# A change to a kernel

A Trainium2 kernel in raw Bass. Each change is traced through the code before it is run; then its result is given, and at the end why.

## The inputs

From the reference program:

~~~python
D_MODEL = 1024
BATCH = 1
SEQ = 256
DEPTH = 2
LRU_WIDTH = 512
LRU_BLOCKS = 8
LRU_BLOCK = LRU_WIDTH // LRU_BLOCKS
LRU_C = 8.0
CONV_WIDTH = 4
RWKV_HEADS = 8
RWKV_HEAD = 64
RWKV_WIDTH = RWKV_HEADS * RWKV_HEAD
W_LORA = 64
A_LORA = 64
G_LORA = 128
LN_X_EPS = 1e-5 * RWKV_HEAD
MLSTM_HEADS = 8
MLSTM_HEAD = 128
MLSTM_WIDTH = MLSTM_HEADS * MLSTM_HEAD
MLSTM_CHUNK = 128
D_FF = 2816
N_EXPERTS = 8
TOP_K = 2
EXPERT_BLOCK = 256
RMS_EPS = 1e-6
EVEN_IN = 2 * LRU_WIDTH + 3 * RWKV_WIDTH + W_LORA + A_LORA + G_LORA
ODD_IN = 2 * MLSTM_WIDTH + 2 * MLSTM_HEADS
kernel_name = 'hybrid_rglru_rwkv7_mlstm_moe'
~~~

The reference program's inputs, by name, type and shape:

~~~text
x: float32 [1, 256, 1024]
l0_norm_mix: float32 [1024]
l0_w_in: float32 [1024, 2816]
l0_conv_w: float32 [4, 512]
l0_conv_b: float32 [512]
l0_gate_a_w: float32 [8, 64, 64]
l0_gate_a_b: float32 [512]
l0_gate_x_w: float32 [8, 64, 64]
l0_gate_x_b: float32 [512]
l0_lru_lambda: float32 [512]
l0_shift_mu: float32 [1792]
l0_w0: float32 [512]
l0_w_up: float32 [64, 512]
l0_a0: float32 [512]
l0_a_up: float32 [64, 512]
l0_g_up: float32 [128, 512]
l0_k_k: float32 [512]
l0_k_a: float32 [512]
l0_r_k: float32 [8, 64]
l0_ln_x_w: float32 [512]
l0_ln_x_b: float32 [512]
l0_w_out: float32 [1024, 1024]
l0_norm_ffn: float32 [1024]
l0_ffn_w1: float32 [1024, 2816]
l0_ffn_w3: float32 [1024, 2816]
l0_ffn_w2: float32 [2816, 1024]
l1_norm_mix: float32 [1024]
l1_w_in: float32 [1024, 2064]
l1_conv_w: float32 [4, 1024]
l1_conv_b: float32 [1024]
l1_wq: float32 [8, 128, 128]
l1_wk: float32 [8, 128, 128]
l1_wv: float32 [8, 128, 128]
l1_ig_b: float32 [8]
l1_fg_b: float32 [8]
l1_mh_norm_w: float32 [1024]
l1_w_out: float32 [1024, 1024]
l1_norm_ffn: float32 [1024]
l1_router: float32 [1024, 8]
l1_moe_w1: float32 [8, 1024, 2816]
l1_moe_w3: float32 [8, 1024, 2816]
l1_moe_w2: float32 [8, 2816, 1024]
final_norm: float32 [1024]
~~~

## The kernel

This version passes the check below. Parts that the changes do not touch are left out, as marked.

~~~python
from contextlib import ExitStack
import numpy as np
import concourse.bass as bass
from concourse import mybir
ALU = mybir.AluOpType
ACT = mybir.ActivationFunctionType
AX = mybir.AxisListType
F32 = mybir.dt.float32
I32 = mybir.dt.int32
U32 = mybir.dt.uint32
U8 = mybir.dt.uint8
P = 128
T = 256
D = 1024
KD = D // P
CH = T // P
F = 2816
NF = F // P
RS = NF // 2
NPAIR = NF // 2
ND = KD // 2
NPROD = 7
STARTS = 7
P1, P6, P5, P7, P4, P2, P3 = range(1, NPROD + 1)
E = 8
HD = 64
L = 64
NC = T // L
LV = 6
DECAY = float(np.exp(-0.5))
SLOTS = 96
PASSES = -(-T // SLOTS)
HALF = F // 2
QN = HALF // 4
NB = QN // 32
STAGES = 2 * E
UNITS = STAGES * KD
PAIRED = E * NB
USLOTS = 10
OVER_SLOTS = 6
DSLOTS = 8
OVER_PAIRS = 6
# ... lines 43 to 48 stand in the diff
for _name, _n in [("l0_norm_mix", 8), ("l0_conv_w", 16), ("l0_conv_b", 4), ("l0_gate_a_b", 4),
                  ("l0_gate_x_b", 4), ("l0_lru_lambda", 4), ("l0_shift_mu", 14), ("l0_w0", 4),
                  ("l0_a0", 4), ("l0_k_k", 4), ("l0_k_a", 4), ("l0_r_k", 4), ("l0_ln_x_w", 4),
                  ("l0_ln_x_b", 4), ("l0_norm_ffn", 8), ("l1_norm_mix", 8), ("l1_conv_w", 32),
                  ("l1_conv_b", 8), ("l1_mh_norm_w", 8), ("l1_norm_ffn", 8), ("moe_norm", 8)]:
    VECS[_name] = NV
    NV += _n
EPS, MEAN_D, ONES, BLK, IDENT, BLKM, SU, FLOOR, IOTA, ROWS = [2 * (i > 0) + P * (i - (i > 0)) for i in range(10)]
MASKS, LOW, EYE = ROWS + P, ROWS + 2 * P, ROWS + 2 * P + (LV - 1) * L
MEANS, PICK = EYE + L, EYE + L + 32
TOK, QUARTER, EVEN, ODD = [PICK + 32 + i for i in (0, 2, 4, 5)]
RANKS, FIRST_KEY, SHORT, CAPS = [PICK + 40 + E * i for i in range(4)]
ROWS_LAST = PICK + 40 + 4 * E
NCONST = ROWS_LAST + P
def constants():
    s, t = np.arange(P)[:, None], np.arange(P)[None, :]
    c = np.zeros((P, NCONST), np.float32)
    c[:, IDENT:IDENT + P] = s == t
    c[:, BLK:BLK + P] = s // HD == t // HD
    c[:, ONES:ONES + P] = 1.0
    c[:, MEAN_D:MEAN_D + P] = 1.0 / D
    c[:, BLKM:BLKM + P] = (s // HD == t // HD) / HD
    c[:, SU:SU + P] = s < t
    c[:, FLOOR:FLOOR + P] = np.where(s <= t, 0.0, 1000.0)
    c[:, IOTA:IOTA + P] = t
    c[:, ROWS:ROWS + P] = np.concatenate([np.arange(32), np.arange(64, 96), np.arange(32, 64), np.arange(32, 64)])
    c[:, ROWS_LAST:ROWS_LAST + P] = np.concatenate([np.arange(32), np.arange(64, 96), np.arange(32), np.arange(64, 96)])
# ... lines 76 to 82 stand in the diff
    c[:, TOK], c[:, TOK + 1] = p + 1, p + 1 + P
    c[:, QUARTER] = p // 32 - 4
    c[:, EVEN], c[:, ODD] = (p // 32) % 2 == 0, (p // 32) % 2 == 1
    c[:, EPS] = 1e-6
    c[:, EPS + 1] = 1e-5 * HD
    s, t = s % L, np.arange(L)[None, :]
    c[:, MASKS:MASKS + L] = s < t
    c[:, MASKS + L:MASKS + 2 * L] = s <= t
    c[:, EYE:EYE + L] = s == t
    low = np.zeros((P, LV, L), np.float32)
    for lv in range(LV):
        b = 1 << lv
        low[:, lv] = (s // (2 * b) == t // (2 * b)) & ((s // b) % 2 == 1) & ((t // b) % 2 == 0)
    c[:, LOW:LOW + (LV - 1) * L] = low[:, 1:].reshape(P, (LV - 1) * L)
    first = np.concatenate([(s // 2 == t // 2) & (s % 2 == 0) & (t % 2 == 1), low[:, 0] > 0], 1).astype(np.uint8)
    return c, first
def hybrid_rglru_rwkv7_mlstm_moe(nc, A, out):
    ctx = ExitStack()
    with ctx:
        def sb(name, shape, dt=F32):
            return ctx.enter_context(nc.sbuf_tensor(name, shape, dt))
        def sem(name):
            return ctx.enter_context(nc.semaphore(name))
        REG = RS * D
        W = sb("W", [P, 3 * REG + D])
        RA, RB, RC = 0, REG, 2 * REG
        x = sb("x", [P, KD, T])
        xn = sb("xn", [P, KD, T])
        SN = 12900
        SLOT9, PAIR4, PAIR5, PAIR6 = 12640, 8544, 10592, 6496
        S = sb("S", [P, SLOT9 + 8 * QN])
        cf = sb("cf", [P, NCONST])
        lm = sb("lm", [P, 2 * L], U8)
        vec = sb("vec", [P, NV])
        misc = sb("misc", [P, 96])
        rs = W[:, RC + RS * D:RC + RS * D + T]
        ps = ctx.enter_context(nc.psum_tensor("ps", [P, 8, 512], F32))
        def view(buf, start, pattern, /, **dims):
            n = 1
            for v in dims.values():
                n *= v
            return buf[:, start:start + n].rearrange(pattern, **dims)
        def col(name, j):
            return vec[:, VECS[name] + j:VECS[name] + j + 1]
        def con(at, rows=slice(0, P), n=P):
            return cf[rows, at:at + n]
        WIN_BLOCKS = [(20, 2), (12, 2), (14, 2), (8, 4), (0, 4), (16, 4), (4, 4)]
        win = []
        at = RA
        for j0, n in WIN_BLOCKS:
            win.append(view(W, at, "p (k n) -> p k n", k=KD, n=n * P))
            at += KD * n * P
        fill = view(S, 12640, "p (a n) -> p a n", a=3, n=P)
        wo0 = view(W, RC, "p (k n) -> p k n", k=KD, n=D)
        small0 = W[:, RC + KD * D:RC + KD * D + 2048]
        gate_a = view(small0, 0, "p (j n) -> p j n", j=4, n=P)
        gate_x = view(small0, 512, "p (j n) -> p j n", j=4, n=P)
        lora_up = view(small0, 1024, "p (j n) -> p j n", j=4, n=P)
# ... lines 141 to 220 left out
        sq2 = view(S, 2 * KD * SLOTS, "p (k t) -> p k t", k=KD, t=T)
# ... lines 222 to 236 left out
        xg = view(S, take(2 * KD * SLOTS), "p (r k s) -> p r k s", r=2, k=KD, s=SLOTS)
# ... lines 238 to 243 left out
        OH = view(S, take(CH * E * SLOTS), "p (c e s) -> p c e s", c=CH, e=E, s=SLOTS)
# ... lines 245 to 247 left out
        rowsel = S[:, at - CH * E * SLOTS:at - CH * E * SLOTS + E * SLOTS].rearrange("p (b s) -> p b s", s=32)
# ... lines 249 to 254 left out
        xg_over = view(W, UN * OVER_SLOTS, "p (e k s) -> p e k s", e=E, k=KD, s=SLOTS)
# ... lines 256 to 297 left out
        dve_seq, act_seq, filled = sem("dve_seq"), sem("act_seq"), sem("filled")
# ... lines 299 to 341 left out
        oh_done, ohg_done, sgt_done, sg_out = [sem(n) for n in ("oh_done", "ohg_done", "sgt_done", "sg_out")]
        m_u, m_silu, m_hid, m_ht, m_d, m_yout, m_sc, m_add, m_gather, m_xg = [sem(n) for n in
            ("m_u", "m_silu", "m_hid", "m_ht", "m_d", "m_yout", "m_sc", "m_add", "m_gather", "m_xg")]
# ... lines 345 to 375 left out
        def tiles(n, g):
            return (0, 2) if n == 0 and g // 2 in SMALL else (0, 1, 2)
# ... lines 378 to 411 left out
        def _(sp):
# ... lines 413 to 433 left out
            load2(0)
            for p in range(3, NPAIR):
                if p == 3:
                    sp.wait_ge(up_done, 2)
                else:
                    sp.wait_ge(prod, prods(p - 3, NPROD))
                load13(p)
            sp.wait_ge(prod, prods(8, NPROD))
            load2(1)
            sp.wait_ge(prod, prods(9, NPROD))
            load2(2)
            w = A["l1_w_in"].rearrange("(k p) n -> p k n", p=P)
            sp.wait_ge(prod, prods(NPAIR, NPROD))
            sp.dma_start(wxm, w[:, :, 0:D]).then_inc(in_xm, 16)
            sp.dma_start(wgt, A["wgt"].rearrange("p (k n) -> p k n", k=KD)).then_inc(in_rt, 16)
            sp.wait_ge(prod, prods(NPAIR + 1, NPROD))
            load2(3)
            sp.wait_ge(prod, prods(NPAIR + 2, NPROD))
            sp.dma_start(wqkv, A["wqkv"].rearrange("p (a h n) -> p a h n", a=3, h=8)).then_inc(in_qkv, 16)
            sp.wait_ge(prod, prods(NPAIR + 3, NPROD))
            sp.dma_start(wz, w[:, :, D:2 * D]).then_inc(in_z, 16)
            sp.dma_start(wrt, A["wrt"].rearrange("p (k e) -> p k e", k=KD)).then_inc(in_wrt, 16)
            sp.wait_ge(row_m, 1)
            sp.dma_start(m_rows, row[:, 2, :]).then_inc(in_m, 16)
            sp.wait_ge(in_m, IM0 + 16)
            for h in range(8):
                sp.dma_start(m_all[:, h, :], m_rows[h:h + 1, :].broadcast_to([P, T])).then_inc(in_m, 16)
            u13 = A["moe13"].rearrange("(u p) n -> u p n", p=P)
            u2 = A["moe2"].rearrange("(u p) n -> u p n", p=P)
            expert = {}
            def read_experts():
                for p in range(1, E):
                    expert[p] = sp.value_load(chosen_expert[0:1, p:p + 1], min_val=1, max_val=E - 1)
            def chosen_rows(src, p, i, n):
                at = sp.snap(expert[p] * n + i, min_val=n, max_val=E * n - 1)
                return src[bass.ds(at, 1)].rearrange("u p n -> (u p) n")
            def load_u(n, u):
                p, i = divmod(u, 2 * KD)
                src = chosen_rows(u13, p, i, 2 * KD) if p else u13[u]
                sp.dma_start(w13[unit_slot(n, u)], src.rearrange("p (w q n) -> p w q n", w=2, q=4)).then_inc(in_u[unit_slot(n, u)], 16)
            def load_d(n, v):
                p, i = divmod(v, NB)
                src = chosen_rows(u2, p, i, NB) if p else u2[v]
                sp.dma_start(w2t[pair_slot(n, v)], src).then_inc(in_d[pair_slot(n, v)], 16)
            def refill_unit(n, u):
                ahead = OVER_SLOTS if n else USLOTS
                if u + ahead < UNITS:
                    sp.wait_ge(m_u, UNITS * n + u + 1)
                    load_u(n, u + ahead)
            def refill_up(n, g):
                for k in range(KD):
                    refill_unit(n, g * KD + k)
            def refill_down(n, pair):
                ahead = OVER_PAIRS if n else DSLOTS
                if pair + ahead < PAIRED:
                    sp.wait_ge(m_d, PAIRED * n + pair + 1)
                    load_d(n, pair + ahead)
            def first_refills():
# ... lines 492 to 498 stand in the diff
                            if NB * e + p + DSLOTS < NB * (E - 1):
                                refill_down(0, NB * e + p)
                for pair in range(NB * (E - 1) - DSLOTS, PAIRED - DSLOTS):
                    refill_down(0, pair)
                sp.wait_ge(m_u, LAST + 1)
                sp.dma_start(wrow, A["wf"].broadcast_to([P, D])).then_inc(in_wf, 16)
            def refills(n):
                refill_up(n, 0)
                for e in range(E):
                    refill_up(n, 2 * e + 1)
                    for p in range(5):
                        refill_down(n, NB * e + p)
                    if e < E - 1:
                        refill_up(n, 2 * e + 2)
                    for p in range(5, NB):
                        refill_down(n, NB * e + p)
            load_u(0, 9)
            load_d(0, 3)
            sp.wait_ge(p1, 4)
            sp.dma_start(wo1, A["l1_w_out"].rearrange("(k p) n -> p k n", p=P)).then_inc(in_wo1, 16)
            sp.wait_ge(p1, 8)
            for i in (4, 5, 6, 7):
                load_u(0, i)
            sp.wait_ge(nd_done, 8)
            for i in range(4):
                load_u(0, i)
            load_d(0, 5)
            sp.wait_ge(wo1_part, WP0 + 1)
            load_u(0, 8)
            sp.wait_ge(wo1_part, WP0 + 2)
            load_d(0, 0)
            sp.wait_ge(y1_done, 8)
            load_d(0, 4)
            sp.wait_ge(wo_done, 8)
            load_d(0, 1)
            load_d(0, 2)
            sp.wait_ge(tk_done, 4)
            sp.wait_ge(mean_done, 4)
            load_d(0, 7)
            sp.wait_ge(flag_done, 1)
            over = sp.value_load(flag[0:1, 0:1], min_val=0, max_val=1)
            read_experts()
            first_refills()
            with sp.If(over != 0):
                sp.wait_ge(in_wf, WF0 + 16)
                for n in range(1, PASSES):
                    read_experts()
                    sp.wait_ge(m_u, UNITS * n)
                    for i in range(OVER_SLOTS):
                        load_u(n, i)
                    sp.wait_ge(m_d, NB * E * n)
                    for v in range(OVER_PAIRS):
                        load_d(n, v)
                    if n == 1:
                        sp.wait_ge(m_add, adds(1, 0))
                        sp.wait_ge(pool_io, 16 * CH)
                        for c in range(CH):
                            sp.dma_start(xback[:, c, :], x_rows[P * c:P * (c + 1), :]).then_inc(in_xr, 16)
# ... lines 557 to 596 left out
        def _(pe):
# ... lines 598 to 1021 left out
                if square:
                    pe.wait_ge(sq_done, 3 * KD + k + 1)
                    ins = mm(ps[g, 0, 0:T], con(MEANS, n=32), sq2[:, k, :], turn < 4, turn >= 12)
                else:
                    pe.wait_ge(res_done, 16 + max(k + 1, 2))
                    ins = mm(ps[g, 0, 0:T], wrt[:, k, :], x[:, k, :], turn < 4, turn >= 12)
            ins.then_inc(mean_done, 1)
            def tokens(i):
                for c in range(CH):
                    for k in range(4):
                        ins = nc.tensor.transpose(ps[:, 4 + 2 * i + c, k * P:(k + 1) * P], x[:, 4 * i + k, c * P:(c + 1) * P], con(IDENT))
                    ins.then_inc(tk_done, 1)
            tokens(0)
            pe.wait_ge(parts_out, 1)
            for c in range(CH):
                ins = mm(ps[:, 1, 16 * c:16 * c + 16], parts[:, c * P:(c + 1) * P], con(PICK, n=16), True, True)
            ins.then_inc(lg_done, 1)
            tokens(1)
            turning(3, 0, 2, True)
            pe.wait_ge(sel_done, 1)
            mm(ps[:, 0, 16:24], con(SU), rt[:, 12, :], True, True)
            mm(ps[:, 0, 24:32], con(ONES), rt[:, 12, :], True, False)
            mm(ps[:, 0, 24:32], con(SU), rt[:, 13, :], False, True).then_inc(pos_done, 1)
            pe.wait_ge(tk_out, 1)
            mm(ps[:, 4, 0:8], con(ONES), rt[:, 12, :], True, False)
            mm(ps[:, 4, 0:8], con(ONES), rt[:, 13, :], False, True).then_inc(count_done, 1)
            def gather_first(j):
                if j == 0:
                    pe.wait_ge(oh_done, 1)
                    pe.wait_ge(tk_out, 4)
                if j >= 2:
                    pe.wait_ge(m_xg, j - 1)
                for k in (2 * j, 2 * j + 1):
                    for c in range(CH):
                        ins = mm(ps[:, 6 + j % 2, (k % 2) * SLOTS:(k % 2 + 1) * SLOTS],
                                 xtok[:, c, k * P:(k + 1) * P], OH[:, c, 0, :], c == 0, c == 1)
                ins.then_inc(m_gather, 1)
            def gather(n, i):
                e0, e1 = GATHERS[i]
                pe.wait_ge(oh_done, 2 * n + (1 if i == 0 else 2))
                if n:
                    pe.wait_ge(xs_done, XS0 + 2 * CH)
                o, w = (e1 - e0) * SLOTS, KD * n * len(GATHERS)
                for k in range(KD):
                    if i == 0:
                        bank, at = k // 2, (k % 2) * o
                    else:
                        bank, at = 6 + k % 2, 0
                        if k >= 2:
                            pe.wait_ge(m_xg, xgs(n) + 4 + 8 * (i - 1) + k - 1)
                        elif i == 2:
                            pe.wait_ge(m_xg, xgs(n) + 12)
                        else:
                            pe.wait_ge(sg_out, sgs(n) + 3 + k)
                    for c in range(CH):
                        rows = xsc[:, c, :].rearrange("p (m k) -> p k m", k=KD)[:, k, :] if i else xsc[:, c, k * P:(k + 1) * P]
                        ins = mm(ps[:, bank, at:at + o], rows,
                                 OH[:, c, e0:e1, :].rearrange("p e s -> p (e s)"), c == 0, c == 1)
                    if i or k % 2:
# ... lines 1081 to 1086 stand in the diff
                ins.then_inc(rr_done, 1)
            def scatter_matrices(n):
                pe.wait_ge(ohg_done, n + 1)
                if n == 0:
                    for c in range(CH):
                        ins = nc.tensor.transpose(ps[:, 7, T + c * P:T + (c + 1) * P], OHg[:, E - 1, c, :], con(IDENT))
                    ins.then_inc(sgt_done, 1)
                    return
                for i in range(4):
                    if i >= 2:
                        pe.wait_ge(sg_out, sgs(n) + i - 1)
                    for u in range(2):
                        for c in range(CH):
                            ins = nc.tensor.transpose(ps[:, 6 + i % 2, u * T + c * P:u * T + (c + 1) * P], OHg[:, 2 * i + u, c, :], con(IDENT))
                    ins.then_inc(sgt_done, 1)
            def scatter(n, e, c):
                if n == 0 and e < E - 1:
                    if c == 0:
                        pe.wait_ge(m_yout, e + 1)
                        pe.wait_ge(sel_made, e + 1)
                    else:
                        pe.wait_ge(m_add, adds(0, e) + 2)
                    t = slice(c * P, (c + 1) * P)
                    for i in range(2):
                        ins = mm(ps[:, 6 + i, :], slot_sel[0][half(i), t], ye[half(i), 0:512], True, e in SMALL, skip_group_check=True)
                        if e in SMALL:
                            ins.then_inc(m_sc, 1)
                    for odd in range(2) if e not in SMALL else ():
                        for i in range(2):
                            ins = mm(ps[:, 6 + i, T * odd:T * odd + T], slot_sel[1 + odd][half(i), t], ye[half(i), 512:768], False, odd == 1, skip_group_check=True)
                            if odd:
                                ins.then_inc(m_sc, 1)
                    return
                if n == 0:
                    if c == 0:
                        pe.wait_ge(m_hid, hids(0, STAGES))
                        pe.wait_ge(m_yout, E)
                    for i in range(2):
                        h = half(i)
                        mm(ps[:, 2 * c + i, :], SG[h, E - 2, c * P:(c + 1) * P], ye[h, 0:512], True, True).then_inc(m_sc, 1)
                    return
                if e == E - 1:
                    pe.wait_ge(m_add, adds(n, e))
                elif c == 0:
                    pe.wait_ge(m_yout, yts(n) + e + 1)
                pe.wait_ge(m_hid, hids(n, min(2 * e + 3, STAGES - 1)) + 1 + c)
                for i in range(2):
                    if e == E - 1 and c == 0:
                        pe.wait_ge(m_yout, yts(n) + e + i + 1)
                        pe.wait_ge(y_half, YH0 + 2 * n + i - 1)
                    ins = mm(ps[:, 2 * c + i, :], SG[:, e, c * P:(c + 1) * P], ye[:, 512 * i:512 * (i + 1)], True, True)
                    if i or e == E - 1:
                        ins.then_inc(m_sc, 1)
            def up(n, g):
                e = g // 2
                if g >= 4 and g % 2 == 0 and n:
                    pe.wait_ge(m_add, adds(n, e - 1))
                if n == 0 and g == 0:
                    pe.wait_ge(count_out, 1)
                if n == 0 and g >= 2 and g % 2 == 0:
                    pe.wait_ge(xg_done, XG0 + e)
                if n and g in (0, 2, 8):
                    pe.wait_ge(m_xg, xgs(n) + {0: 4, 2: 12, 8: 20}[g])
                before = (n, g - 1) if g else (n - 1, STAGES - 1)
                for k in range(KD):
                    u = g * KD + k
                    pe.wait_ge(in_u[unit_slot(n, u)], unit_in(n, u))
                    rows = xg_over[:, e] if n else xg[:, (e + 1) % 2]
                    if n == 0 and g == 0:
                        pe.wait_ge(m_xg, k // 2 + 1)
                    for t in tiles(n, g):
                        if k == 0 and (n or g):
                            pe.wait_ge(m_hid, hids(*before) + (tiles(*before).index(t) + 1 if t in tiles(*before) else 0))
                        for w in range(2):
                            for q in range(4):
                                ins = mm(ps[32 * q:32 * q + 32, 2 * t + w, 0:QN], rows[:, k, 32 * t:32 * t + 32],
                                         w13[unit_slot(n, u)][:, w, q, :], k == 0, k == KD - 1)
# ... lines 1164 to 1169 stand in the diff
                        down(0, e2, p)
            def down(n, e, p):
                if p == 0:
                    pe.wait_ge(m_ht, hids(n, 2 * e + 1))
                    if n or e:
                        pe.wait_ge(m_yout, yts(n) + e)
                    if n == 0 and e:
                        pe.wait_ge(m_add, adds(0, e))
                    if n == 0 and e == 0:
                        pe.wait_ge(ix_done, IX0 + 1)
                        pe.wait_ge(sg_out, 1)
                if p == 5:
                    pe.wait_ge(m_ht, hids(n, 2 * e + 2))
                v = NB * e + p
                pe.wait_ge(in_d[pair_slot(n, v)], pair_in(n, v))
                w2p = w2t[pair_slot(n, v)].rearrange("p (u n) -> p u n", u=2)
                for turn in range(2 if n == 0 and e in SMALL else 3):
                    if turn == 2 and n == 0 and e < E - 1:
                        for u in range(2):
                            h, b = divmod(2 * p + u, NB)
                            for g in range(4):
                                ins = mm(ps[32 * g:32 * g + 32, 7, 0:T], hidT[:, h, 1, 32 * b:32 * b + 32], w2p[:, u, T * g:T * (g + 1)],
                                         p == 0 and u == 0, p == NB - 1 and u == 1, skip_group_check=True)
                        continue
                    for g in range(4):
                        i, odd = divmod(g, 2)
                        u, t = (odd, 1) if turn == 2 else (turn, 2 * odd)
                        h, b = divmod(2 * p + u, NB)
                        ins = mm(ps[32 * g:32 * g + 32, 6 + turn // 2, :], hidT[:, h, t, 32 * b:32 * b + 32],
                                 w2p[:, u, 512 * i:512 * (i + 1)], p == 0 and turn != 1, p == NB - 1 and turn != 0,
# ... lines 1200 to 1207 stand in the diff
                    down(0, E - 1, p)
                for c in range(CH):
                    scatter(0, E - 1, c)
            def experts(n):
                gather(n, 0)
                up(n, 0)
                scatter_matrices(n)
                gather(n, 1)
                up(n, 1)
                gather(n, 2)
                pe.wait_ge(m_xg, xgs(n) + 20)
                for p in range(5):
                    down(n, 0, p)
                for e in range(E):
                    if e < E - 1:
                        up(n, 2 * e + 2)
                    for p in range(5, NB):
                        down(n, e, p)
                    if e < E - 1:
                        up(n, 2 * e + 3)
                        for p in range(5):
                            down(n, e + 1, p)
                            if p in (1, 2):
                                scatter(n, e, p - 1)
                for c in range(CH):
                    scatter(n, E - 1, c)
            turning(3, 0, 1, True)
            gather_first(0)
            gather_first(1)
            up(0, 0)
            pe.wait_ge(flag_done, 1)
            over = pe.value_load(flag[0:1, 0:1], min_val=0, max_val=1)
            first_experts()
            with pe.If(over != 0):
                for n in range(1, PASSES):
                    pe.wait_ge(m_add, adds(n, 0))
                    experts(n)
        @block.scalar
        def _(act):
            n = [0]
            def step(ins):
                n[0] += 1
                ins.then_inc(act_seq, 1)
                act.wait_ge(act_seq, n[0])
            A_ = nc.scalar.activation
            act.dma_start(vec[:, :], A["vecs"]).then_inc(in_con, 16)
            act.dma_start(cf[:, 0:ONES], A["cf"][:, 0:ONES]).then_inc(in_con, 16)
            act.dma_start(lm[:, :], A["lm"]).then_inc(in_late, 16)
            act.dma_start(gb[:, :], A["gb"]).then_inc(in_late, 16)
            def norm_squares(ready, squares=xn):
                for k in range(KD):
                    ready(k)
                    A_(squares[:, k, :], x[:, k, :], ACT.Square).then_inc(sq_done, 1)
            def norm_root(i, bank):
                A_(misc[:, 86:87], con(EPS, n=1), ACT.Sqrt)
                act.wait_ge(mean_done, i + 1)
                if i:
                    act.wait_ge(xn_done, KD * min(i, 3))
                A_(rs[:, :], ps[:, bank, 0:T], ACT.Sqrt, bias=con(EPS, n=1)).then_inc(root_done, 1)
# ... lines 1267 to 1441 left out
            def gathered(n, i):
                e0, e1 = GATHERS[i]
                for k in range(KD):
                    if i == 0:
                        act.wait_ge(m_gather, xgs(n) + k // 2 + 1)
                        src = ps[:, k // 2 if n else 6 + k // 2 % 2, (k % 2) * (e1 - e0) * SLOTS:(k % 2 + 1) * (e1 - e0) * SLOTS]
                    else:
                        act.wait_ge(m_gather, xgs(n) + 4 + 8 * (i - 1) + k + 1)
                        src = ps[:, 6 + k % 2, 0:(e1 - e0) * SLOTS]
                    ins = A_(xg_over[:, e0:e1, k, :] if n else xg[:, 1:2, k, :], src.rearrange("p (e s) -> p e s", e=e1 - e0), ACT.Copy, scale=col("moe_norm" if i else "l1_norm_ffn", k))
                    if i or k % 2:
                        ins.then_inc(m_xg, 1)
            def scatter_matrices(n):
                for i in range(4):
                    act.wait_ge(sgt_done, sgs(n) + i + 1)
                    A_(SG[:, 2 * i:2 * i + 2, :].rearrange("p e t -> p (e t)"), ps[:, 6 + i % 2, :], ACT.Copy).then_inc(sg_out, 1)
# ... lines 1458 to 1464 left out
            def expert_out(n, e):
                act.wait_ge(m_d, NB * (E * n + e + 1))
                if n == 0:
                    if e:
                        act.wait_ge(m_sc, adds(0, e))
                    if e in SMALL:
# ... lines 1471 to 1481 left out
            def experts(n):
# ... lines 1483 to 1485 left out
                if n:
                    scatter_matrices(n)
# ... lines 1488 to 1527 left out
        def _(dve):
# ... lines 1529 to 1974 left out
            def gather_matrices(es, scaled):
                for e in es:
                    for c in range(CH):
                        if scaled:
                            ins = V.tensor_scalar(OH[:, c, e, :], con(IOTA, n=SLOTS), rt[:, 14 + c, e:e + 1], rt[:, 6, 4 + c:5 + c], ALU.is_equal, ALU.mult)
                        else:
                            ins = V.tensor_scalar(OH[:, c, e, :], con(IOTA, n=SLOTS), rt[:, 14 + c, e:e + 1], None, ALU.is_equal)
                ins.then_inc(oh_done, 1)
            def row_matrices(es):
                for e in es:
                    for c in range(CH):
                        ins = V.tensor_scalar(OH[:, c, e, :], con(IOTA, n=SLOTS), rt[:, 14 + c, e:e + 1], con(TOK + c, n=1), ALU.is_equal, ALU.mult)
                return ins
            def scatter_rows(es, order):
                for e in es:
                    for c in range(CH):
                        ins = V.tensor_scalar(OHg[:, e, c, :], con(order), rt[:, 14 + c, e:e + 1], rt[:, 8 + c, e:e + 1], ALU.is_equal, ALU.mult)
                ins.then_inc(ohg_done, 1)
            gather_matrices(range(0, 1), True)
            def across(v):
                return v.unsqueeze(1).broadcast_to([P, E, E])
            V.tensor_copy(old4[:, 0:2, :], rt[:, 14:16, :])
            V.tensor_copy(old4[:, 3, :], iota8)
            dve.wait_ge(count_done, 1)
            step(V.tensor_copy(old4[:, 2, :], ps[:, 4, 0:8]), count_out)
            step(V.scalar_tensor_tensor(key, old4[:, 2, :], float(E), con(FIRST_KEY, n=E), ALU.mult, ALU.add))
            step(V.tensor_tensor(less, across(key), key.unsqueeze(2).broadcast_to([P, E, E]), ALU.is_lt))
            step(V.reduce_sum(rank, less, AX.X))
            step(V.tensor_tensor(perm, across(rank), con(RANKS, n=E).unsqueeze(2).broadcast_to([P, E, E]), ALU.is_equal))
            V.tensor_tensor(less, perm.rearrange("p a e -> p e a"), across(iota8), ALU.mult)
            for a in range(4):
                ins = V.tensor_tensor(moved[:, a], perm, across(old4[:, a, :]), ALU.mult)
            step(ins)
            V.reduce_sum(place, less, AX.X)
            step(V.reduce_sum(new4, moved, AX.X))
            V.tensor_copy(chosen_expert[0:1, :], new4[0:1, 3, :])
            step(V.tensor_tensor(new4[:, 2, :], new4[:, 2, :], con(CAPS, n=E), ALU.subtract))
            step(V.reduce_max(rt[:, 6, 2:3], new4[:, 2, :], AX.X))
            step(V.tensor_scalar(rt[:, 6, 3:4], rt[:, 6, 2:3], 0.0, None, ALU.is_gt))
            V.tensor_copy(flag[0:1, 0:1], rt[0:1, 6, 3:4]).then_inc(flag_done, 1)
            step(V.tensor_scalar(old4[:, 0:2, :], new4[:, 0:2, :], 31.5, None, ALU.is_gt))
            step(V.tensor_tensor(old4[:, 0:2, :], old4[:, 0:2, :], con(SHORT, n=E).unsqueeze(1).broadcast_to([P, CH, E]), ALU.mult))
            step(V.tensor_tensor(rt[:, 14:16, :], new4[:, 0:2, :], old4[:, 0:2, :], ALU.add))
            for c in range(CH):
                for k in range(2):
                    ins = V.tensor_scalar(chosen[:, c, k, :], iota8, rt[:, 4 + c, k:k + 1], None, ALU.is_equal)
            step(ins)
            step(V.tensor_tensor(chosen, chosen, place.unsqueeze(1).unsqueeze(1).broadcast_to([P, CH, 2, E]), ALU.mult))
            step(V.reduce_sum(rt[:, 4:6, 0:2], chosen, AX.X))
            step(V.tensor_tensor(rt[:, 6, 0:2], rt[:, 2:4, 1], rt[:, 2:4, 0], ALU.subtract))
            step(V.tensor_tensor(rt[:, 6, 0:2], rt[:, 6, 0:2], rt[:, 6, 4:6], ALU.mult), rt_exp_in)
            dve.wait_ge(rt_exp, 1)
            step(V.tensor_scalar(rt[:, 7, 0:2], rt[:, 6, 0:2], 1.0, None, ALU.add))
            step(V.reciprocal(rt[:, 7, 0:2], rt[:, 7, 0:2]))
            step(V.tensor_tensor(rt[:, 7, 2:4], rt[:, 7, 0:2], rt[:, 6, 0:2], ALU.mult))
            for c in range(CH):
                V.tensor_scalar(rt[:, 8 + c, :], iota8, rt[:, 4 + c, 0:1], rt[:, 7, c:c + 1], ALU.is_equal, ALU.mult)
                ins = V.tensor_scalar(rt[:, 10 + c, :], iota8, rt[:, 4 + c, 1:2], rt[:, 7, 2 + c:3 + c], ALU.is_equal, ALU.mult)
            step(ins)
            step(V.tensor_tensor(rt[:, 8:10, :], rt[:, 8:10, :], rt[:, 10:12, :], ALU.add))
            scatter_rows(range(E - 1, E), ROWS_LAST)
            row_matrices(range(1, E))
            dve.wait_ge(m_gather, 4)
            row_matrices(range(0, 1)).then_inc(oh_done, 1)
            def slots():
                dve.wait_ge(rr_done, RR0 + 1)
                V.tensor_tensor(rowsel[:, 0:16, :], ps[:, 6, :].rearrange("p (b s) -> p b s", s=32),
                                con(PICK, n=32).unsqueeze(1).broadcast_to([P, 16, 32]), ALU.mult)
                step(V.tensor_tensor(rowsel[:, 16:24, :], ps[:, 7, 0:T].rearrange("p (b s) -> p b s", s=32),
                                     con(PICK, n=32).unsqueeze(1).broadcast_to([P, 8, 32]), ALU.mult))
                step(V.reduce_sum(vrow, rowsel, AX.X))
                vr = vrow.rearrange("p (e b) -> p e b", b=3)
                step(V.tensor_scalar(v6, vr[:, :, 0], con(EVEN, n=1), None, ALU.mult))
                for c in range(CH):
                    for odd in range(2):
                        ins = V.tensor_scalar(token_of[1 + odd][:, c, :], vr[:, :, 1], con((EVEN, ODD)[odd], n=1), None, ALU.mult)
                step(ins)
                step(V.scalar_tensor_tensor(v6, vr[:, :, 2], con(ODD, n=1), v6, ALU.mult, ALU.add))
                for c in range(CH):
                    V.tensor_scalar(token_of[0][:, c, :], v6, -1.0 - P * c, None, ALU.add)
                    for odd in range(2):
                        V.tensor_scalar(token_of[1 + odd][:, c, :], token_of[1 + odd][:, c, :], -1.0 - P * c, None, ALU.add)
                step(V.tensor_scalar(tok4, vrow, 0.0, 8.0 * T, ALU.is_equal, ALU.mult))
                step(V.tensor_scalar(vrow, vrow, 4.0, con(QUARTER, n=1), ALU.mult, ALU.add))
                V.tensor_tensor(gidx[:, :], tok4, vrow, ALU.add)
                dve.wait_ge(sgt_done, 1)
                dve.wait_ge(pool_io, 16 * CH)
                V.tensor_copy(SG[:, E - 2, :], ps[:, 7, T:2 * T]).then_inc(sg_out, 1)
                V.memset(landed, 0.0).then_inc(ix_done, 1)
            def slots_of(e):
                for a in range(1 if e in SMALL else 3):
                    for c in range(CH):
                        ins = V.tensor_scalar(slot_sel[a][:, c * P:(c + 1) * P], con(IOTA), token_of[a][:, c, e:e + 1], None, ALU.is_equal)
                ins.then_inc(sel_made, 1)
            def scattered(e, c):
                for i in range(2):
                    o = slice(512 * i, 512 * (i + 1))
                    dve.wait_ge(m_sc, adds(0, e) + 2 * c + i + 1)
                    V.scalar_tensor_tensor(xtok[:, c, o], ps[:, 6 + i, :], rt[:, 8 + c, e:e + 1], xtok[:, c, o], ALU.mult, ALU.add).then_inc(m_add, 1)
            def gathered(e):
                dve.wait_ge(g_in, gins(e))
                for b in tiles(0, 2 * e):
                    ins = V.transpose(turned[:, T * b:T * (b + 1)], landed[:, T * b:T * (b + 1)])
                step(ins)
                V.memset(landed, 0.0)
                w0 = VECS["moe_norm"]
                for b in tiles(0, 2 * e):
                    ins = V.tensor_tensor(xg[:, (e + 1) % 2, :, 32 * b:32 * b + 32], turned[:, T * b:T * (b + 1)].rearrange("p (k s) -> p k s", k=KD),
                                          vec[:, w0:w0 + KD].unsqueeze(2).broadcast_to([P, KD, 32]), ALU.mult)
                ins.then_inc(xg_done, 1)
            def add(n, e, c):
                dve.wait_ge(m_sc, adds(n, e) + c + 1)
                V.tensor_tensor(xtok[:, c, :], xtok[:, c, :], ps[:, 2 * c:2 * c + 2, :].rearrange("p b n -> p (b n)"), ALU.add).then_inc(m_add, 1)
            def add_half(first, c, i, done):
                dve.wait_ge(m_sc, first + 2 * c + i + 1)
                return V.tensor_tensor(xtok[:, c, 512 * i:512 * (i + 1)], xtok[:, c, 512 * i:512 * (i + 1)], ps[:, 2 * c + i, :], ALU.add).then_inc(done, 1)
            def last_out(n):
                dve.wait_ge(m_d, NB * E * (n + 1))
                for i in range(2):
                    V.tensor_copy(ye[64:128, 512 * i:512 * (i + 1)], ps[64 * i:64 * i + 64, 7, :]).then_inc(y_half, 1)
            def hidden(n, g):
                e, h = divmod(g, 2)
                for j, t in enumerate(tiles(n, g)):
                    i = hids(n, g) + j
                    dve.wait_ge(m_silu, i + 1)
                    if i:
                        dve.wait_ge(m_ht, i)
                    V.tensor_tensor(hid, sil[:, i % 2, :], ps[:, 2 * t + 1, 0:QN], ALU.mult).then_inc(m_hid, 1)
                    dve.wait_ge(m_hid, i + 1)
                    if t == 0:
                        if g == 0:
                            dve.wait_ge(sgt_done, sgs(n + 1))
                        if g >= 2:
# ... lines 2108 to 2116 stand in the diff
                if n == 0:
                    gathered(2)
                for e in range(E):
                    if e < E - 1:
                        if n == 0:
                            slots_of(e)
                        hidden(n, 2 * e + 2)
                        for c in range(CH) if n == 0 else ():
                            scattered(e, c)
                        hidden(n, 2 * e + 3)
                        if n == 0 and e + 3 < E:
                            gathered(e + 3)
                        if n:
                            for c in range(CH):
                                add(n, e, c)
                if n:
                    last_out(n)
            def added(n):
                for c, i in ((0, 0), (0, 1), (1, 0), (1, 1)):
                    add_half(adds(n, E - 1), c, i, m_add)
                dve.wait_ge(m_add, adds(n + 1, 0))
            dve.wait_ge(flag_done, 1)
            over = dve.value_load(flag[0:1, 0:1], min_val=0, max_val=1)
            experts(0)
            with dve.If(over != 0):
                dve.wait_ge(xs_done, XS0 + CH)
                for turn in range(1, PASSES):
                    added(turn - 1)
                    V.tensor_scalar(rt[:, 14:16, :], rt[:, 14:16, :], -float(SLOTS), None, ALU.add).then_inc(pos_shifted, 1)
                    dve.wait_ge(pos_shifted, PS0 + turn)
                    gather_matrices(range(0, 1), False)
                    gather_matrices(range(1, E), False)
                    scatter_rows(range(E), ROWS)
                    experts(turn)
                dve.wait_ge(m_sc, adds(PASSES, 0))
                dve.wait_ge(in_wf, WF0 + 32)
            def scaled(c, i):
                o = slice(512 * i, 512 * (i + 1))
                V.scalar_tensor_tensor(xtok[:, c, o], xtok[:, c, o], frec[:, c:c + 1], wrow[:, o], ALU.mult, ALU.mult).then_inc(xn_done, 1)
            def total(c):
                dve.wait_ge(sq_done, 4 * KD + 2 * c + 2)
                V.tensor_tensor(ftot[:, c:c + 1], fsum[:, 2 * c:2 * c + 1], fsum[:, 2 * c + 1:2 * c + 2], ALU.add).then_inc(sum_done, 1)
            def inverse(c):
                dve.wait_ge(root_done, 5 + c)
                step(V.reciprocal(frec[:, c:c + 1], frec[:, c:c + 1]))
            for c, i in ((0, 0), (0, 1), (1, 0)):
                add_half(adds(0, E - 1), c, i, xn_done)
            total(0)
            add_half(adds(0, E - 1), 1, 1, xn_done)
            dve.wait_ge(in_wf, WF0 + 16)
            inverse(0)
            scaled(0, 0)
            total(1)
            scaled(0, 1)
            inverse(1)
            scaled(1, 0)
            scaled(1, 1)
def inputs_of(i):
# ... lines 2175 to 2229 left out
~~~

## The check

Each version is built for the chip and then run in the instruction-level simulator with its race detector on. The run must end, and the outputs must be finite and agree with the reference within bounds. A version can fail by a data race, a semaphore race, a deadlock, NaN or inf, wrong values, a read of memory that it has not written, or a refusal by the build. The simulator fills memory that was never written with NaN and refuses most reads of bytes that still belong to an earlier tile. The race detector takes semaphore waits and drains, with what follows from them, as order. Queue order serves between TensorE's matmuls and transposes, except in the row-tile case below; on another engine it does not order a compute instruction's write after an earlier compute instruction's read, whatever the distance. It also counts as data races, when nothing orders them, two engines on one PSUM bank and 32-partition quadrant, reads included; two matmuls from different row tiles of one tiling mode into one bank and quadrant; and two Pool instructions in which different Q7 cores both read or both write the same 16 partitions, the cores being counted from each operand's start partition. A wait on an engine's compute instruction covers its earlier compute instructions. Most reads of SBUF or PSUM bytes last written under another tensor's name are refused, padding included.

## Change 1, to the kernel above

~~~diff
--- before.py
+++ after.py
@@ -43,6 +43,7 @@
 GATHERS = ((0, 1), (1, 4), (4, 8))
 SMALL = (1, 4, 7)
 SMALL_CAP = 64
+ROWS_AT, PAIR6_AT = 4, 6
 ORDER = [7] + [SMALL.index(p) if p in SMALL else len(SMALL) + [q for q in range(1, E) if q not in SMALL].index(p) for p in range(1, E)]
 VECS = {}
 NV = 0
@@ -76,7 +77,7 @@
     c[:, RANKS:RANKS + E] = ORDER
     c[:, FIRST_KEY:FIRST_KEY + E] = [100000.0] + list(range(1, E))
     c[:, SHORT:SHORT + E] = [32.0 * (p in SMALL) for p in range(E)]
-    c[:, CAPS:CAPS + E] = [SMALL_CAP if p in SMALL else SLOTS for p in range(E)]
+    c[:, CAPS:CAPS + E] = 0.0
     c[:, MEANS + 8] = 1.0 / D
     c[:, PICK:PICK + 32] = s % 32 == np.arange(32)[None, :]
     p = np.arange(P)
@@ -492,7 +493,7 @@
                 for g in range(STAGES):
                     for k in range(KD):
                         refill_unit(0, g * KD + k)
-                        if g * KD + k == KD + 2:
+                        if g * KD + k == PAIR6_AT:
                             sp.wait_ge(ix_done, IX0 + 1)
                             load_d(0, 6)
                         for e, p in pairs_behind(g, k):
@@ -1081,6 +1082,7 @@
                         ins.then_inc(m_gather, 1)
             def slot_rows():
                 pe.wait_ge(oh_done, 2)
+                pe.wait_ge(m_xg, 4)
                 for bank, b0, b1 in ((6, 0, 512), (7, 512, E * SLOTS)):
                     for c in range(CH):
                         ins = mm(ps[:, bank, 0:b1 - b0], con(ONES), OH[:, c, :, :].rearrange("p e s -> p (e s)")[:, b0:b1], c == 0, c == 1)
@@ -1164,6 +1166,9 @@
                     ins.then_inc(m_u, 1)
                     if n == 0 and g == 0 and k < 2:
                         gather_first(k + 2)
+                    if n == 0 and g == 0 and k == ROWS_AT:
+                        slot_rows()
+                        scatter_matrices(0)
                     if n == 0 and g % 2 and g >= 3 and k < CH:
                         scatter(0, (g - 3) // 2, k)
                     for e2, p in pairs_behind(g, k) if n == 0 else ():
@@ -1200,8 +1205,6 @@
                                  skip_group_check=True)
                 ins.then_inc(m_d, 1)
             def first_experts():
-                slot_rows()
-                scatter_matrices(0)
                 for g in range(1, STAGES):
                     up(0, g)
                 for p in range(NB):
@@ -2108,9 +2111,9 @@
                             dve.wait_ge(m_d, NB * (E * n + e - 1) + (NB if h else 6))
                     V.transpose(hidT[:, h, t, :], hid).then_inc(m_ht, 1)
             def experts(n):
-                hidden(n, 0)
                 if n == 0:
                     slots()
+                hidden(n, 0)
                 if n == 0:
                     gathered(1)
                 hidden(n, 1)
~~~

### Trace

1. The diff by hunk.
   - Constants: adds `ROWS_AT, PAIR6_AT = 4, 6`.
   - `CAPS` columns become 0.0. They feed `new4[:, 2, :]`, `rt[:, 6, 3:4]` and `flag`.
   - SP: `load_d(0, 6)` moves from `KD + 2` = 10 to trip 6, behind `ix_done`.
   - PE `slot_rows`: new wait `m_xg` ≥ 4. It writes banks 6 and 7.
   - PE `up(0, 0)`: at k = 4 it calls `slot_rows()` and `scatter_matrices(0)`.
   - PE `first_experts`: those two calls are removed.
   - DVE `experts(0)`: `slots()` now precedes `hidden(0, 0)`.

2. Do zero caps break the values? The DVE subtracts 0 from the counts, takes the maximum and tests `is_gt` 0. Some expert has tokens, so `flag` is 1 and the `If(over != 0)` bodies always run, with PASSES = ceil(256/96) = 3. Positions drop by 96 per pass. A small expert's position 64 was raised by 32 to 96, so it becomes slot 0 of pass 1. A token already handled has a negative position, matches no IOTA entry and adds zero. The arithmetic remains valid, and the branch is meant to give a right result. Parts of it are left out.

3. Can PE reach k = 4? `gather_first(0)` and `gather_first(1)` come before `up`. At k = 0 and 1 it calls `gather_first(2)` and `gather_first(3)`, waiting for `m_xg` ≥ 1 and 2. `m_gather` then reaches 4, which releases `row_matrices(range(0, 1)).then_inc(oh_done, 1)` and makes `oh_done` 2. ACT's four copies bring `m_xg` to 4. `slot_rows` can proceed, and its waits do not depend on a later PE instruction.

4. Are the banks free for `slot_rows`? `up` uses `2 * t + w`, banks 0 to 5. `gather_first` used 6 and 7, and ACT read them. `m_xg` ≥ 4 covers all four pairs of copies, so the matmuls into bank 6 (columns 0:512) and bank 7 (0:256) follow those reads. This closes.

5. Does SP at trip 6 close a cycle? `refill_unit(0, 6)` waits `m_u` ≥ 7 and issues unit 16, then SP waits `ix_done`. That increment ends `slots()`, which needs `rr_done`, `sgt_done` ≥ 1 (both from PE at k = 4) and `pool_io` ≥ 32. PE's units 0 to 9 were loaded earlier, so k = 4 never waits on this SP trip. The producer of `pool_io` is left out. No cycle is visible.

6. What waits went with the old DVE order? Previously `hidden(0, 0)` ran first, with
   `if t == 0: if g == 0: dve.wait_ge(sgt_done, sgs(n + 1))`.
   Pass 0 makes one `sgt_done` increment, on the last transpose of `scatter_matrices(0)`. `sgs(1)` should therefore be 1; its definition is left out, but ACT's later waits start from it. Everything in `slots()` therefore ran after the transposes into bank 7.

7. What orders `slots()` now? It begins with `dve.wait_ge(rr_done, RR0 + 1)`. The increment sits on the last matmul of `slot_rows`. The DVE then reads `ps[:, 6, :]` and next `ps[:, 7, 0:T]`, on all 128 partitions. PE, straight after `slot_rows`, runs `pe.wait_ge(ohg_done, 1)` and transposes into `ps[:, 7, T + c * P:T + (c + 1) * P]`, columns 256:384 and 384:512 of bank 7.

8. Does `ohg_done` order the transposes after that read? It is raised by `scatter_rows(range(E - 1, E), ROWS_LAST)`, before `row_matrices` and long before `slots()`. It is already 1 when PE arrives, so the transposes do not await the DVE read.

9. Does another wait order the read after the transposes? `dve.wait_ge(sgt_done, 1)` is in `slots()`, but below both `rowsel` reads, just before the `SG` copy. The `rr_done` wait covers only PE instructions up to its increment, and the transposes come later. Neither direction is ordered.

10. Do disjoint columns help? Columns 0:256 and 256:512 are different bytes, but the Trainium skill's PSUM page says that two engines on one bank and 32-partition quadrant collide even at disjoint columns. All four quadrants are shared, and the check counts this as a race.

11. Other places: the `SG` copy from bank 7 follows `sgt_done`. Bank 7's next PE use, in `down(0, 0, 0)`, waits `ix_done`. `load_d(0, 6)` also waits `ix_done`, after the last use of `rowsel`. These close.

12. Weighing: the cap change only forces the extra passes, and no cycle appears. The unordered pair is the bank 7 read by DVE in `slots()` against PE's transposes in `scatter_matrices(0)`. It occurs in pass 0, lacks an order on every schedule, and comes before any overflow pass. The forecast is a data race by PSUM bank conflict.

Verdict before the run: it fails with a data race (chance of passing: 7 in 100).

### Result

The version failed with a data race.

~~~text
PsumBankConflict: PSUM bank conflict (core 0): DVE READ(ps) and the earlier PE WRITE(ps) both use PSUM bank 7, partitions 0-31, and nothing orders them: the earlier instruction is PE instruction #2324 and engine DVE is only synchronized with PE instructions through #2322.
Prior Instruction I-7852 :  PE Matmult out=[dt.float32@ps_set+3968:[[4096, 128], [1, 128]]] in=[dt.float32@cf_set+386:[[1898, 128], [1, 128]], dt.float32@S_set+4512:[[15456, 128], [1, 128]]] start_tensor_calc=True stop_tensor_calc=True is_transpose=True tile_size=(128, 128) tile_position=(0, 0)  update:S[sgt_done]++1
Current Instruction I-23540 : DVE TensorTensor out=[dt.float32@S_set+7264:[[15456, 128], [1, 256]]] in=[dt.float32@ps_set+3584:[[4096, 128], [1, 256]], dt.float32@cf_set+1698:[[1898, 128], [0, 8], [1, 32]]] op=AluOpType.mult  update:S[dve_seq]++1
~~~

## Trying a fix

Steps 7 to 9 found it: PE #2324 is the last transpose (offset 3968, bank 7 column 384), the DVE operand at 3584 is `ps[:, 7, 0:T]`, and #2322, before both transposes, carries `rr_done`. Hoisting the `sgt_done` wait above the `rowsel` reads orders them.

~~~diff
--- before.py
+++ after.py
@@ -2042,4 +2042,5 @@
             def slots():
                 dve.wait_ge(rr_done, RR0 + 1)
+                dve.wait_ge(sgt_done, 1)
                 V.tensor_tensor(rowsel[:, 0:16, :], ps[:, 6, :].rearrange("p (b s) -> p b s", s=32),
                                 con(PICK, n=32).unsqueeze(1).broadcast_to([P, 16, 32]), ALU.mult)
@@ -2061,5 +2062,4 @@
                 step(V.tensor_scalar(vrow, vrow, 4.0, con(QUARTER, n=1), ALU.mult, ALU.add))
                 V.tensor_tensor(gidx[:, :], tok4, vrow, ALU.add)
-                dve.wait_ge(sgt_done, 1)
                 dve.wait_ge(pool_io, 16 * CH)
                 V.tensor_copy(SG[:, E - 2, :], ps[:, 7, T:2 * T]).then_inc(sg_out, 1)
~~~

Both transposes now precede either `rowsel` read, and PE next writes bank 7 in `down(0, 0, 0)`, behind `ix_done`. The moved wait adds no cycle: PE needs only `ohg_done`, raised before `slots()`. What remains is a second fault hidden by the first, in left-out aliases of `landed` and `SG` now written before `hidden(0, 0)`, or in the passes that zero caps force. A pass is likely. Chance of passing: 80 in 100.

The patched version passed the check.

The pass confirms that waiting for `sgt_done` above both `rowsel` reads ends the reported race in the simulator; the patched version was not run on a chip. The patch cures the fault by ordering both reads after both transposes. It gives up the overlap of the bank 6 read with the bank 7 transposes and keeps every part of the change. The second fault that the forecast feared in left-out aliases did not appear.

## Why change 1 failed

The deciding rule, in the check's text and the Trainium skill's PSUM page, concerns bank and quadrant, so disjoint bytes do not help. By that page an overlap on a chip raises `PSUM_COLLISION` and mostly corrupts the read. Whether the two meet depends on timing (not run). Before the change, `hidden(0, 0)` ran first, and its `dve.wait_ge(sgt_done, sgs(n + 1))` ordered the reads.

The trace in hindsight. The forecast was right. Steps 6 to 10 decided it: the lost wait in `hidden(0, 0)`, the too early `ohg_done`, and bank 7 shared at disjoint columns.

Step 3 is false in "ACT's four copies bring `m_xg` to 4": `gathered(0, 0)` makes KD = 8 copies and increments on odd k, giving four increments. Step 4's "four pairs of copies" has it right.

Step 6 took `sgs(1)` as 1 with its definition left out; the added wait names the count 1 and does not rest on it. Step 5 left the producer of `pool_io` open, and step 2 touched partly unprinted branches. The patched version settles those two doubts for the simulator: no deadlock there, and values within bounds with the zero caps.

To carry over. When a block that accesses PSUM moves ahead of another block on the same engine, list the waits it used to inherit. Then check that an order remains between each of its accesses and every access by another engine to the same bank and quadrant, reads and other columns included.
